# A change to a kernel

A Trainium2 kernel in Tile for eight cores. Each change is traced through the code before it is run; then its result is given, and at the end why.

## The inputs

From the reference program:

~~~python
D_MODEL = 1024
BATCH = 1
SEQ = 1024
DEPTH = 1
GRID_W = 64
D_MIX = D_MODEL
D_ATTN = D_MIX // 2
D_FOUR = D_MIX - D_ATTN
N_HEADS_A = 8
HEAD_DIM = D_ATTN // N_HEADS_A
WIN_H = 8
WIN_W = 16
N_FOUR_GROUPS = 8
FOUR_GROUP_DIM = D_FOUR // N_FOUR_GROUPS
D_PROJ = 3 * D_ATTN + D_FOUR
N_EXPERT_GROUPS = 4
EXPERTS_PER_GROUP = 8
N_EXPERTS = N_EXPERT_GROUPS * EXPERTS_PER_GROUP
TOP_K_FINE = 2
D_EXPERT = D_MODEL // 4
RMS_EPS = 1e-6
kernel_name = "hymba_natten_fnet_hiermoe_encoder"
_drawn_inputs = setup_float32
def setup_float32(seed: int = 0) -> dict:
    key = jax.random.key(0)
    ks = jax.random.split(key, 18)
    f32 = jnp.float32
    nrm = lambda k, shape, s: jax.random.normal(k, shape, f32) * s
    gain = lambda k, shape: 1.0 + 0.05 * jax.random.normal(k, shape, f32)
    return {
        "x": jax.random.normal(ks[0], (BATCH, SEQ, D_MODEL), f32),
        "norm_mix": gain(ks[1], (DEPTH, D_MODEL)),
        "w_in": nrm(ks[2], (DEPTH, D_MODEL, D_PROJ), D_MODEL ** -0.5),
        "rpb": nrm(ks[3], (DEPTH, N_HEADS_A, 2 * WIN_H - 1, 2 * WIN_W - 1), 0.5),
        "w_four": nrm(ks[4], (DEPTH, N_FOUR_GROUPS, FOUR_GROUP_DIM, FOUR_GROUP_DIM), FOUR_GROUP_DIM ** -0.5),
        "b_four": nrm(ks[5], (DEPTH, D_FOUR), 0.02),
        "g_attn_out": gain(ks[6], (DEPTH, D_ATTN)),
        "g_four_out": gain(ks[7], (DEPTH, D_FOUR)),
        "w_out": nrm(ks[8], (DEPTH, D_MIX, D_MODEL), D_MIX ** -0.5),
        "norm_moe": gain(ks[9], (DEPTH, D_MODEL)),
        "w_router_coarse": nrm(ks[10], (DEPTH, D_MODEL, N_EXPERT_GROUPS), D_MODEL ** -0.5),
        "b_router_coarse": nrm(ks[11], (DEPTH, N_EXPERT_GROUPS), 0.01),
        "w_router_fine": nrm(ks[12], (DEPTH, D_MODEL, N_EXPERTS), D_MODEL ** -0.5),
        "b_router_fine": nrm(ks[13], (DEPTH, N_EXPERTS), 0.01),
        "w_gate": nrm(ks[14], (DEPTH, N_EXPERTS, D_MODEL, D_EXPERT), D_MODEL ** -0.5),
        "w_up": nrm(ks[15], (DEPTH, N_EXPERTS, D_MODEL, D_EXPERT), D_MODEL ** -0.5),
        "w_down": nrm(ks[16], (DEPTH, N_EXPERTS, D_EXPERT, D_MODEL), D_EXPERT ** -0.5),
        "norm_final": gain(ks[17], (D_MODEL,)),
    }
def setup_float32(seed=0):
    import zlib
    import numpy as np
    out = dict(_drawn_inputs(seed))
    spreads = {}
    factors = {'b_router_coarse': 13.188, 'b_router_fine': 4.128}
    for name, (base, spread) in spreads.items():
        noise = np.random.default_rng([zlib.crc32(name.encode()), seed]).standard_normal(out[name].shape)
        drawn = base * np.exp(spread * noise) if base else spread * noise
        out[name] = __import__('jax').numpy.asarray(drawn.astype(out[name].dtype))
    for name, factor in factors.items():
        out[name] = (out[name] * factor).astype(out[name].dtype)
    return out
def setup_inputs():
    return {k: jnp.asarray(v).astype(jnp.bfloat16) for k, v in setup_float32(0).items()}
~~~

## The kernel

This version passes the check below.

~~~python
import contextlib
import numpy as np
import ml_dtypes
import concourse.bass as bass
import concourse.tile as tile
from concourse import mybir
F32 = mybir.dt.float32
BF = mybir.dt.bfloat16
U32 = mybir.dt.uint32
OP = mybir.AluOpType
AF = mybir.ActivationFunctionType
AX = mybir.AxisListType
CORES = ("core_a", "core_b", "hbm")
GROUPS = [list(range(8))]
EPS = 1e-6
NEG = -1.0e30
def input_shard_spec():
    return {
        "rpb": (None, CORES, None, None),
        "w_four": (None, CORES, None, None),
        "b_four": (None, CORES),
        "w_gate": (None, CORES, None, None),
        "w_up": (None, CORES, None, None),
        "w_down": (None, CORES, None, None),
    }
def _consts():
    bf = ml_dtypes.bfloat16
    p = np.arange(128)
    ident = np.eye(128)
    flip = np.zeros((128, 128))
    for h in range(2):
        for i in range(64):
            flip[64 * h + i, 64 * h + 63 - i] = 1.0
    upper = (p[:, None] < p[None, :]).astype(float)
    ones = np.ones((128, 128))
    slots = np.tile(np.arange(1, 129)[None, :], (128, 1))
    q = 63 - (p % 64)
    cs = np.clip(q - 8, 0, 48)
    kc = np.arange(64)
    mask = np.where((kc[None] >= cs[:, None]) & (kc[None] < cs[:, None] + 16), 0.0, NEG)
    c = np.arange(64)
    ang = 2 * np.pi * ((c[:, None] * c[None]) % 64) / 64
    ch = np.zeros((128, 128))
    ch[:64, :64] = np.cos(ang) / 8
    ch[:64, 64:] = np.sin(ang) / 8
    alt = np.zeros((128, 1024))
    alt[0] = np.where(np.arange(1024) % 2 == 0, 1.0, -1.0) / 32
    alt[1] = 1.0
    tw = np.zeros((128, 8, 4, 7))
    tw[..., 0] = p[:, None, None]
    tw[..., 1] = 128.0 * np.arange(8)[None, :, None] - 4096.0
    tw[..., 4] = 1.0
    early = np.concatenate([ident, ones, flip, mask, ch], axis=1).astype(bf)
    late = np.concatenate([alt, upper, slots, tw.reshape(128, -1)], axis=1).astype(bf)
    t = np.arange(512)
    k = np.arange(513)
    ang = 2 * np.pi * ((t[:, None] * k[None]) % 1024) / 1024
    dft = np.stack([np.cos(ang) / 32, -np.sin(ang) / 32])
    dft = dft.reshape(2, 4, 128, 513).transpose(2, 0, 1, 3).reshape(128, -1).astype(bf)
    io = np.zeros((128, 2), np.float32)
    io[:, 0] = p
    io[:, 1] = -p
    return early, late, dft, io
def kernel(tc, ins, outs):
    nc = tc.nc
    early_np, late_np, dft_np, io_np = _consts()
    cd = [nc.inline_tensor(a, name=n) for a, n in
          ((early_np, "early"), (late_np, "late"), (dft_np, "dft"), (io_np, "iotas"))]
    E = mybir.EngineType
    with contextlib.ExitStack() as st:
        st.enter_context(tc.manual_schedule(engines={E.PE, E.DVE, E.Activation, E.SP}))
        _body(tc, nc, ins, outs[0], st, cd)
def _body(tc, nc, ins, out, st, cd):
    V, S, G, T, SY = nc.vector, nc.scalar, nc.gpsimd, nc.tensor, nc.sync
    early_d, late_d, dft_d, io_d = cd
    sb = st.enter_context(tc.tile_pool(name="sb", bufs=1))
    wk = st.enter_context(tc.tile_pool(name="wk", bufs=2))
    ps = st.enter_context(tc.tile_pool(name="ps", bufs=5, space=bass.MemoryType.PSUM))
    pt = st.enter_context(tc.tile_pool(name="pt", bufs=3, space=bass.MemoryType.PSUM))
    dr = st.enter_context(tc.tile_pool(name="dr", bufs=1, space=bass.MemoryType.DRAM))
    def mm():
        return ps.tile([128, 512], F32, name="mm", tag="mm")
    def tp():
        return pt.tile([128, 1024], BF, name="tp", tag="tp")
    def after(ins_, dep):
        tc.add_manual_dep(ins_.ins, dep.ins.name,
                          mybir.DependencyInfo(mybir.DependencyClass.Sync, mybir.DependencyReason.DATA),
                          reason="paced load")
    early = sb.tile([128, early_d.shape[1]], BF, name="earlyt")
    xa = sb.tile([128, 8, 1024], BF, name="xa", tag="xa")
    wi = sb.tile([128, 8, 4, 64], BF, name="wi")
    gmix = sb.tile([128, 8], BF, name="gmix")
    x2 = ins["x"][0]
    def load_x(q, i):
        q.dma_start(out=xa[:, i, :], in_=x2[i * 128 : (i + 1) * 128, :])
    S.dma_start(out=early[:], in_=early_d[:, :])
    load_x(SY, 0)
    S.dma_start(out=gmix[:], in_=ins["norm_mix"][0, :].rearrange("(p k) -> p k", k=8))
    load_x(SY, 1)
    load_x(S, 2)
    load_x(SY, 3)
    pid = SY.partition_id()
    for b in range(4):
        SY.dma_start(
            out=wi[:, :, b, :],
            in_=ins["w_in"][0, :, bass.ds(pid * 64 + b * 512, 64)].rearrange("(p k) c -> p k c", k=8),
        )
    for i in range(4, 8):
        load_x(SY, i)
    ident, ones, flip = early[:, 0:128], early[:, 128:256], early[:, 256:384]
    mask, chd = early[:, 384:448], early[:, 448:576]
    half = sb.tile([128, 8], F32, name="half")
    G.memset(half[:], -0.5)
    rp = sb.tile([15, 160], BF, name="rp")
    G.memset(rp[:], 0.0)
    G.dma_start(out=rp[:, 64:95], in_=ins["rpb"][0, 0])
    rp_d = dr.tile([15, 160], BF, name="rp_d")
    G.dma_start(out=rp_d[:, :], in_=rp[:])
    bt = sb.tile([128, 15, 64], BF, name="bt")
    full = rp_d[:, :]
    toep = bass.AP(tensor=full.tensor, offset=full.offset + 16, ap=[[1, 64], [160, 15], [1, 64]])
    wf = sb.tile([64, 64], BF, name="wf")
    G.dma_start(out=wf[:], in_=ins["w_four"][0, 0])
    ab2 = sb.tile([2, 64], BF, name="ab2")
    G.dma_start(out=ab2[1:2, :], in_=ins["b_four"][:, :])
    G.dma_start(out=bt[0:64], in_=toep)
    G.dma_start(out=bt[64:128], in_=toep)
    dft = sb.tile([128, 2, 4, 1024], BF, name="dftt", tag="dftt")
    SY.dma_start(out=dft[:, :, :, 0:513].rearrange("p a i k -> p (a i) k"),
                 in_=dft_d[:, :].rearrange("p (i k) -> p i k", k=513))
    late = sb.tile([128, late_d.shape[1]], BF, name="latet")
    SY.dma_start(out=late[:], in_=late_d[:, :])
    ga = sb.tile([128, 2, 4], BF, name="ga")
    SY.dma_start(out=ga[:, 0, :], in_=ins["g_attn_out"][0, :].rearrange("(p k) -> p k", k=4))
    SY.dma_start(out=ga[:, 1, :], in_=ins["g_four_out"][0, :].rearrange("(p k) -> p k", k=4))
    wo = sb.tile([128, 2, 4, 1024], BF, name="wo")
    for a in (1, 0):
        SY.dma_start(out=wo[:, a], in_=ins["w_out"][0, a * 512 : a * 512 + 512, :].rearrange("(p k) d -> p k d", k=4))
    alt, upper, slots = late[:, 0:1024], late[:, 1024:1152], late[:, 1152:1280]
    tw = late[:, 1280:1504].rearrange("p (r e c) -> p r e c", r=8, e=4)
    xo = sb.tile([128, 1024], BF, name="xo")
    SY.dma_start(out=xo[:], in_=ins["x"][0, bass.ds(pid * 128, 128), :])
    gmoe = sb.tile([128, 1024], BF, name="gmoe")
    SY.dma_start(out=gmoe[:], in_=ins["norm_moe"][0:1, :].to_broadcast([128, 1024]))
    wr = sb.tile([128, 8, 40], BF, name="wr")
    G.memset(wr[:], 0.0)
    SY.dma_start(out=wr[:, :, 0:4], in_=ins["w_router_coarse"][0].rearrange("(p k) c -> p k c", k=8))
    SY.dma_start(out=wr[:, :, 8:40], in_=ins["w_router_fine"][0].rearrange("(p k) c -> p k c", k=8))
    br = sb.tile([128, 40], BF, name="br")
    G.memset(br[:], NEG)
    SY.dma_start(out=br[:, 0:4], in_=ins["b_router_coarse"][0:1, :].to_broadcast([128, 4]))
    SY.dma_start(out=br[:, 8:40], in_=ins["b_router_fine"][0:1, :].to_broadcast([128, 32]))
    io = sb.tile([128, 2], F32, name="io")
    SY.dma_start(out=io[:], in_=io_d[:, :])
    gfin = sb.tile([128, 1024], BF, name="gfin")
    wgu = sb.tile([128, 4, 8, 2, 256], BF, name="wgu")
    wd = sb.tile([128, 4, 2, 1024], BF, name="wd")
    hg_d = dr.tile([1024, 1024], BF, name="hg_d")
    y_d = dr.tile([4224, 1024], BF, name="y_d")
    zero = sb.tile([128, 1024], BF, name="zero")
    xe = [sb.tile([128, 1024], BF, name=f"xe{e}") for e in range(4)]
    def load_expert(e, dep):
        a = SY.dma_start(out=wgu[:, e, :, 0, :], in_=ins["w_gate"][0, e].rearrange("(p k) f -> p k f", k=8))
        if dep is not None:
            after(a, dep)
        SY.dma_start(out=wgu[:, e, :, 1, :], in_=ins["w_up"][0, e].rearrange("(p k) f -> p k f", k=8))
        SY.dma_start(out=wd[:, e], in_=ins["w_down"][0, e].rearrange("(p k) d -> p k d", k=2))
    gmf = sb.tile([128, 8], F32, name="gmf")
    V.tensor_copy(out=gmf[:], in_=gmix[:])
    pm = mm()
    T.matmul(pm[64:128, 0:64], lhsT=chd[0:64, 0:64], rhs=wf[:], start=True, stop=True)
    T.matmul(pm[64:128, 64:128], lhsT=chd[0:64, 64:128], rhs=wf[:], start=True, stop=True)
    mx = sb.tile([128, 128], BF, name="mx")
    my = sb.tile([128, 128], BF, name="my")
    xT = sb.tile([128, 8, 1024], BF, name="xT", tag="xT")
    ss = sb.tile([128, 8], F32, name="ss")
    ws = sb.tile([128, 8, 256], BF, name="ws")
    rstd = sb.tile([128, 8], F32, name="rstd")
    rb = sb.tile([128, 1024], F32, name="rb")
    qT = sb.tile([64, 1024], BF, name="qT")
    kT = sb.tile([64, 1024], BF, name="kT")
    vu = sb.tile([128, 1024], BF, name="vu")
    ur = sb.tile([128, 1025], BF, name="ur")
    G.memset(ur[:, 0:1], 0.0)
    ve = sb.tile([128, 8, 64], BF, name="ve")
    vo = sb.tile([128, 8, 64], BF, name="vo")
    ms = sb.tile([128, 8], F32, name="ms")
    def transpose_x(i):
        t = tp()
        for k in range(8):
            T.transpose(t[:, k * 128 : (k + 1) * 128], xa[:, i, bass.ds(k, 128, step=8)], ident)
        V.tensor_copy(out=xT[:, :, i * 128 : (i + 1) * 128], in_=t[:].rearrange("p (k t) -> p k t", k=8))
        junk = wk.tile([128, 1024], BF, name="junk", tag="junk")
        S.activation(junk[:], xa[:, i, :], AF.Square, accum_out=ss[:, i : i + 1])
    def row_scale(h):
        c4 = slice(4 * h, 4 * h + 4)
        hs = slice(512 * h, 512 * h + 512)
        V.tensor_scalar(ms[:, c4], ss[:, c4], 1.0 / 1024, EPS, op0=OP.mult, op1=OP.add)
        G.tensor_tensor(rstd[:, c4], ms[:, c4], half[:, 0:4], op=OP.pow)
        pr = mm()
        for i in range(4):
            dg = wk.tile([128, 128], BF, name="dg", tag="dg")
            V.tensor_scalar(dg[:], ident, rstd[:, 4 * h + i : 4 * h + i + 1], None, op0=OP.mult)
            T.matmul(pr[:, i * 128 : (i + 1) * 128], lhsT=ones, rhs=dg[:], start=True, stop=True)
        S.copy(out=rb[:, hs], in_=pr[:])
    def project(h, c0):
        p_ = mm()
        hs = slice(512 * h, 512 * h + 512)
        for k in range(8):
            T.matmul(p_[:], lhsT=ws[:, k, c0 : c0 + 128], rhs=xT[:, k, hs], start=k == 0, stop=k == 7)
        return p_
    def put_qk(h, pq):
        hs = slice(512 * h, 512 * h + 512)
        V.tensor_tensor(qT[:, hs], pq[0:64, :], rb[0:64, hs], op=OP.mult)
        V.scalar_tensor_tensor(kT[:, hs], pq[64:128, :], 0.125, rb[64:128, hs], op0=OP.mult, op1=OP.mult)
    def put_vu(h, pv):
        hs = slice(512 * h, 512 * h + 512)
        V.tensor_tensor(vu[:, hs], pv[:], rb[:, hs], op=OP.mult)
        one = vu[64:128, 512 * h + 511 : 512 * h + 512]
        back = bass.AP(tensor=one.tensor, offset=one.offset, ap=[list(one.ap[0]), [-1, 512]])
        G.tensor_copy(out=ur[64:128, 513 - 512 * h : 1025 - 512 * h], in_=back)
    def v_tiles(dst, first, n, shift):
        p1 = mm()
        for i in range(n):
            T.matmul(p1[:, i * 64 : (i + 1) * 64],
                     lhsT=vu[0:64, shift + (first + i) * 128 : shift + (first + i + 1) * 128],
                     rhs=ident[0:64, 0:64], start=True, stop=True)
        S.copy(out=dst[:, first : first + n], in_=p1[:, 0 : n * 64].rearrange("p (i c) -> p i c", i=n))
    for i in range(4):
        transpose_x(i)
    for k in range(8):
        V.tensor_scalar(ws[:, k, :], wi[:, k].rearrange("p b c -> p (b c)"), gmf[:, k : k + 1], None, op0=OP.mult)
    V.tensor_copy(out=mx[64:128, :], in_=pm[64:128, 0:128])
    V.tensor_copy(out=my[64:128, 0:64], in_=pm[64:128, 0:64])
    V.tensor_scalar(my[64:128, 64:128], pm[64:128, 64:128], -1.0, None, op0=OP.mult)
    V.tensor_tensor(bt[:], bt[:], mask.unsqueeze(1).to_broadcast([128, 15, 64]), op=OP.add)
    pq0 = project(0, 0)
    transpose_x(4)
    row_scale(0)
    pv0 = project(0, 128)
    put_qk(0, pq0)
    transpose_x(5)
    put_vu(0, pv0)
    transpose_x(6)
    transpose_x(7)
    v_tiles(ve, 0, 4, 0)
    pq1 = project(1, 0)
    row_scale(1)
    pv1 = project(1, 128)
    put_qk(1, pq1)
    put_vu(1, pv1)
    for a in range(2):
        one = dft[:, a, :, 511:512]
        src = bass.AP(tensor=one.tensor, offset=one.offset, ap=[list(one.ap[0]), list(one.ap[1]), [-1, 511]])
        G.tensor_copy(out=dft[:, a, :, 513:1024], in_=src)
    G.memset(zero[:], 0.0)
    gaf = sb.tile([128, 8], F32, name="gaf")
    G.tensor_copy(out=gaf[:], in_=ga[:].rearrange("p a k -> p (a k)"))
    fs = sb.tile([128, 8, 64], BF, name="fs")
    fr = sb.tile([128, 8, 64], BF, name="fr")
    os_ = sb.tile([128, 8, 64], BF, name="os_")
    orr = sb.tile([128, 8, 64], BF, name="orr")
    abt = sb.tile([128, 4, 128], BF, name="abt")
    fo = {}
    def fourier_in():
        pa = mm()
        for i in range(4):
            T.matmul(pa[:, i * 128 : (i + 1) * 128], lhsT=vu[64:128, i * 128 : (i + 1) * 128],
                     rhs=mx[64:128, :], start=True, stop=False)
            T.matmul(pa[:, i * 128 : (i + 1) * 128], lhsT=ur[64:128, i * 128 : (i + 1) * 128],
                     rhs=my[64:128, :], start=False, stop=True)
        S.copy(out=abt[:], in_=pa[:].rearrange("p (i c) -> p i c", i=4))
        p5 = mm()
        T.matmul(p5[0:1, 0:64], lhsT=vu[64:128, 512:513], rhs=mx[64:128, 0:64], start=True, stop=True)
        V.tensor_copy(out=ab2[0:1, :], in_=p5[0:1, 0:64])
    def fourier_out(js):
        if "py" not in fo:
            fo["py"] = mm()
            fo["bn"] = sb.tile([128, 4, 64], BF, name="bn")
        py = fo["py"]
        for j in js:
            o64 = py[:, j * 64 : (j + 1) * 64]
            cols = slice(128 * j, 128 * j + 128)
            for i in range(4):
                T.matmul(o64, lhsT=dft[:, 0, i, cols], rhs=abt[:, i, 0:64], start=i == 0, stop=False)
                T.matmul(o64, lhsT=dft[:, 1, i, cols], rhs=abt[:, i, 64:128] if j < 4 else fo["bn"][:, i, :],
                         start=False, stop=False)
            T.matmul(o64, lhsT=alt[0:2, j * 128 : (j + 1) * 128], rhs=ab2[:], start=False, stop=True)
    stash = {}
    def scores(j):
        re, ro = 2 * j, 2 * j + 1
        se, so = min(max(re - 4, 0), 8), min(max(ro - 4, 0), 8)
        de, do = se - re + 7, so - ro + 7
        sc = mm()
        for h, (r, s0, d0) in enumerate(((re, se, de), (ro, so, do))):
            hp = slice(64 * h, 64 * h + 64)
            T.matmul(sc[hp, :], lhsT=flip[0:64, 0:64], rhs=bt[0:64, d0 : d0 + 8, :], start=True, stop=False)
        for h, (r, s0, d0) in enumerate(((re, se, de), (ro, so, do))):
            hp = slice(64 * h, 64 * h + 64)
            T.matmul(sc[hp, :], lhsT=qT[:, r * 64 : r * 64 + 64], rhs=kT[:, s0 * 64 : s0 * 64 + 512],
                     start=False, stop=True)
        nm = wk.tile([128, 1], F32, name="nm", tag="nm")
        V.tensor_reduce(nm[:], sc[:], axis=AX.X, op=OP.max, negate=True)
        pr_ = wk.tile([128, 512], BF, name="prb", tag="prb")
        rs = wk.tile([128, 1], F32, name="rs", tag="rs")
        S.activation(pr_[:], sc[:], AF.Exp, bias=nm[:], accum_out=rs[:])
        stash[j] = (pr_, rs, se, so)
    def weights_t(j):
        pr_, rs, se, so = stash[j]
        t = tp()
        for k in range(4):
            T.transpose(t[:, k * 128 : (k + 1) * 128], pr_[:, k * 128 : (k + 1) * 128], ident)
        ri = wk.tile([128, 1], F32, name="ri", tag="ri")
        V.reciprocal(out=ri[:], in_=rs[:])
        pT = wk.tile([128, 512], BF, name="pT", tag="pT")
        if j % 2 == 0:
            V.tensor_copy(out=pT[:], in_=t[:, 0:512])
        else:
            S.copy(out=pT[:], in_=t[:, 0:512])
        stash[j] = (pT, ri, se, so)
    def values(j):
        pT, ri, se, so = stash[j]
        po = mm()
        for k in range(4):
            for h, s0 in ((0, se), (1, so)):
                vt = ve[:, s0 // 2 + k] if s0 % 2 == 0 else vo[:, s0 // 2 + k]
                T.matmul(po[64 * h : 64 * h + 64, 0:64], lhsT=pT[:, k * 128 + 64 * h : k * 128 + 64 * h + 64],
                         rhs=vt, start=k == 0, stop=k == 3)
        return V.tensor_scalar(os_[:, j, :], po[:, 0:64], ri[:], None, op0=OP.mult)
    rr = sb.tile([128, 2], F32, name="rr")
    rq = sb.tile([128, 2], F32, name="rq")
    hh = sb.tile([128, 1024], F32, name="hh")
    hb = sb.tile([128, 1024], F32, name="hb")
    hg = sb.tile([128, 1024], BF, name="hg")
    h2 = sb.tile([128, 4], F32, name="h2")
    def out_proj(a, src, dst, base, tail=None):
        flat = src[:].rearrange("p r c -> p (r c)")
        t = tp()
        for k in range(4):
            T.transpose(t[:, k * 128 : (k + 1) * 128], flat[:, bass.ds(k, 128, step=4)], ident)
        mT = wk.tile([128, 512], BF, name="mT", tag="mT")
        V.tensor_copy(out=mT[:], in_=t[:, 0:512])
        junk = wk.tile([128, 1024], BF, name="junk", tag="junk")
        S.activation(junk[:, 0:512], flat, AF.Square, accum_out=rr[:, a : a + 1])
        V.tensor_scalar(rr[:, a : a + 1], rr[:, a : a + 1], 1.0 / 512, EPS, op0=OP.mult, op1=OP.add)
        G.tensor_tensor(rq[:, a : a + 1], rr[:, a : a + 1], half[:, 0:1], op=OP.pow)
        for n in range(2):
            p_ = mm()
            ns = slice(n * 512, (n + 1) * 512)
            for k in range(4):
                T.matmul(p_[:], lhsT=mT[:, k * 128 : (k + 1) * 128], rhs=wo[:, a, k, ns], start=k == 0, stop=k == 3)
            V.scalar_tensor_tensor(dst[:, ns], p_[:], rq[:, a : a + 1], base[:, ns], op0=OP.mult, op1=OP.add)
            if tail is not None:
                tail(n, ns)
    cm = tc.collective(replica_groups=GROUPS, shared_outs=[fr[:], orr[:]], sems=2)
    cc = cm.__enter__()
    def send(o_, i_, sem, **pat):
        inc = cc.remote_dma_broadcast_einops(o_, i_, remote_sem=sem, **pat)
        cc.wait_inc(sem, inc, acquire=[o_])
    scores(0)
    v_tiles(ve, 4, 4, 0)
    v_tiles(vo, 0, 7, 64)
    fourier_in()
    fo["py"] = mm()
    fo["bn"] = sb.tile([128, 4, 64], BF, name="bn")
    V.tensor_scalar(fo["bn"][:], abt[:, :, 64:128], -1.0, None, op0=OP.mult)
    last = None
    for step in range(1, 10):
        if step < 8:
            scores(step)
        if step <= 8:
            weights_t(step - 1)
        if step >= 2:
            last = values(step - 2)
            if step in (3, 6):
                load_expert(step // 3 - 1, last)
        if step <= 4:
            fourier_out((2 * step - 2, 2 * step - 1))
        if step == 4:
            S.copy(out=fs[:], in_=fo["py"][:].rearrange("p (i c) -> p i c", i=8))
            send(fr[:], fs[:], cc.sems[0], rearrange="R p S f -> S p R f")
        if 2 <= step <= 9:
            c = 4 + (step - 2) if step < 6 else step - 6
            V.tensor_scalar(wo[:, c // 4, c % 4, :], wo[:, c // 4, c % 4, :], gaf[:, c : c + 1], None, op0=OP.mult)
        if step == 8:
            out_proj(1, fr, hb, xo)
    send(orr[:], os_[:], cc.sems[1], rearrange="R p S f -> S p R f")
    cm.__exit__(None, None, None)
    w5s = sb.tile([128, 8, 5], F32, name="w5s")
    w5 = sb.tile([128, 8, 5], F32, name="w5")
    cm = tc.collective(replica_groups=GROUPS, shared_outs=[hg_d[:, :], w5[:]], sems=2)
    cc = cm.__enter__()
    def tail(n, ns):
        V.tensor_tensor(hg[:, ns], hh[:, ns], gmoe[:, ns], op=OP.mult)
        junk = wk.tile([128, 1024], BF, name="junk", tag="junk")
        S.activation(junk[:, 0:512], hh[:, ns], AF.Square, accum_out=h2[:, n : n + 1])
    out_proj(0, orr, hh, hb, tail)
    load_expert(2, None)
    send(hg_d[:, :], hg[:], cc.sems[0], repeat="R p f -> S (R p) f")
    t = tp()
    for k in range(8):
        T.transpose(t[:, k * 128 : (k + 1) * 128], hg[:, bass.ds(k, 128, step=8)], ident)
    hT = sb.tile([128, 1024], BF, name="hT")
    V.tensor_tensor(h2[:, 2:3], h2[:, 0:1], h2[:, 1:2], op=OP.add)
    V.tensor_scalar(h2[:, 2:3], h2[:, 2:3], 1.0 / 1024, EPS, op0=OP.mult, op1=OP.add)
    G.tensor_tensor(h2[:, 3:4], h2[:, 2:3], half[:, 0:1], op=OP.pow)
    V.tensor_copy(out=hT[:, 0:512], in_=t[:, 0:512])
    S.copy(out=hT[:, 512:1024], in_=t[:, 512:1024])
    pl = mm()
    for k in range(8):
        T.matmul(pl[:, 0:40], lhsT=hT[:, k * 128 : (k + 1) * 128], rhs=wr[:, k, :], start=k == 0, stop=k == 7)
    lg = sb.tile([128, 40], F32, name="lg")
    V.scalar_tensor_tensor(lg[:], pl[:, 0:40], h2[:, 3:4], br[:], op0=OP.mult, op1=OP.add)
    sm = sb.tile([128, 16], F32, name="sm")
    fm = sb.tile([128, 4, 8], F32, name="fm")
    fe = sb.tile([128, 32], F32, name="fe")
    f8 = sb.tile([128, 8], F32, name="f8")
    V.tensor_reduce(sm[:, 0:1], lg[:, 0:4], axis=AX.X, op=OP.max, negate=True)
    S.activation(sm[:, 4:8], lg[:, 0:4], AF.Exp, bias=sm[:, 0:1], accum_out=sm[:, 1:2])
    V.tensor_scalar(sm[:, 8:12], lg[:, 0:4], sm[:, 0:1], 0.0, op0=OP.add, op1=OP.is_lt)
    V.scalar_tensor_tensor(fm[:], sm[:, 8:12].unsqueeze(2).to_broadcast([128, 4, 8]), NEG,
                           lg[:, 8:40].rearrange("p (g e) -> p g e", g=4), op0=OP.mult, op1=OP.add)
    fmf = fm[:].rearrange("p g e -> p (g e)")
    V.max(out=f8[:], in_=fmf)
    V.tensor_scalar(sm[:, 2:3], f8[:, 0:1], -1.0, None, op0=OP.mult)
    S.activation(fe[:], fmf, AF.Exp, bias=sm[:, 2:3])
    V.scalar_tensor_tensor(fe[:], fmf, f8[:, 1:2], fe[:], op0=OP.is_ge, op1=OP.mult, accum_out=sm[:, 3:4])
    V.tensor_tensor(sm[:, 12:13], sm[:, 3:4], sm[:, 1:2], op=OP.mult)
    V.reciprocal(out=sm[:, 13:14], in_=sm[:, 12:13])
    V.tensor_scalar(w5s[:, :, 0:4], fe[:].rearrange("p (s e) -> p s e", s=8), sm[:, 13:14], None, op0=OP.mult)
    V.tensor_copy(out=w5s[:, :, 4:5], in_=h2[:, 3:4].unsqueeze(1).to_broadcast([128, 8, 1]))
    send(w5[:], w5s[:], cc.sems[1], rearrange="R p S f -> S p R f")
    cm.__exit__(None, None, None)
    yq = sb.tile([128, 8, 1024], BF, name="yq", tag="xa")
    og = sb.tile([128, 8, 1024], BF, name="og", tag="xT")
    for e in range(4):
        G.memset(xe[e][:], 0.0)
    load_expert(3, None)
    for i in range(8):
        SY.dma_start(out=y_d[i * 128 : (i + 1) * 128, :], in_=zero[:])
    SY.dma_start(out=gfin[:], in_=ins["norm_final"][:].unsqueeze(0).to_broadcast([128, 1024]))
    w4 = w5[:, :, 0:4]
    mb = sb.tile([128, 8, 4], BF, name="mb")
    mbf = mb[:].rearrange("p r e -> p (r e)")
    V.tensor_scalar(mb[:], w4, 0.0, None, op0=OP.is_gt)
    pp_ = mm()
    T.matmul(pp_[:, 0:32], lhsT=upper, rhs=mbf, start=True, stop=False)
    for s in range(1, 8):
        T.matmul(pp_[:, 4 * s : 32], lhsT=ones, rhs=mbf[:, 0 : 32 - 4 * s], start=False, stop=s == 7)
    tws = sb.tile([128, 8, 4, 7], BF, name="tws")
    V.tensor_copy(out=tws[:], in_=tw)
    V.tensor_copy(out=tws[:, :, :, 2], in_=w4)
    V.tensor_tensor(tws[:, :, :, 3], w4, tws[:, :, :, 2], op=OP.subtract)
    rb5 = w5[:, :, 4:5].to_broadcast([128, 8, 4])
    V.tensor_copy(out=tws[:, :, :, 5], in_=rb5)
    V.tensor_tensor(tws[:, :, :, 6], rb5, tws[:, :, :, 5], op=OP.subtract)
    pos = sb.tile([128, 32], F32, name="pos")
    V.scalar_tensor_tensor(pos[:], pp_[:, 0:32], 1.0, mbf, op0=OP.add, op1=OP.mult)
    oh = sb.tile([128, 32, 128], BF, name="oh", tag="dftt")
    igf = sb.tile([128, 4], F32, name="igf")
    ig = sb.tile([128, 4], U32, name="ig")
    isc = sb.tile([128, 4], U32, name="isc")
    isf = sb.tile([128, 4], F32, name="isf")
    sv = sb.tile([128, 4, 2], F32, name="sv")
    for e in range(4):
        px = mm()
        for r in range(8):
            c = r * 4 + e
            V.tensor_scalar(oh[:, c, :], slots, pos[:, c : c + 1], None, op0=OP.is_equal)
            T.matmul(px[:, 0:7], lhsT=oh[:, c, :], rhs=tws[:, r, e, :], start=r == 0, stop=r == 7)
        ec = slice(e, e + 1)
        sl = wk.tile([128, 7], F32, name="sl", tag="sl")
        V.tensor_copy(out=sl[:], in_=px[:, 0:7])
        V.scalar_tensor_tensor(ig[:, ec], sl[:, 0:1], 4096.0, sl[:, 1:2], op0=OP.add, op1=OP.add)
        G.indirect_dma_start(
            out=xe[e][:], out_offset=None, in_=hg_d[:, :],
            in_offset=bass.IndirectOffsetOnAxis(ap=ig[:, ec], axis=0),
            bounds_check=1023, oob_is_err=False,
        )
        V.scalar_tensor_tensor(igf[:, ec], sl[:, 0:1], 4096.0, sl[:, 1:2], op0=OP.add, op1=OP.add)
        V.scalar_tensor_tensor(isf[:, ec], sl[:, 4:5], io[:, 1:2], igf[:, ec], op0=OP.mult, op1=OP.add)
        V.tensor_scalar(isc[:, ec], isf[:, ec], io[:, 0:1], None, op0=OP.add)
        V.tensor_tensor(sv[:, e, 1:2], sl[:, 5:6], sl[:, 6:7], op=OP.add)
        V.tensor_tensor(sv[:, e, 0:1], sl[:, 2:3], sl[:, 3:4], op=OP.add)
        V.tensor_tensor(sv[:, e, 0:1], sv[:, e, 0:1], sv[:, e, 1:2], op=OP.mult)
    ex = {}
    def gather_t(e):
        t = tp()
        for k in range(8):
            T.transpose(t[:, k * 128 : (k + 1) * 128], xe[e][:, bass.ds(k, 128, step=8)], ident)
        xeT = wk.tile([128, 1024], BF, name="xeT", tag="xeT")
        V.tensor_copy(out=xeT[:, 0:512], in_=t[:, 0:512])
        S.copy(out=xeT[:, 512:1024], in_=t[:, 512:1024])
        ex[e] = xeT
    def gate_up(e):
        xeT = ex[e]
        pg = mm()
        for k in range(8):
            T.matmul(pg[:], lhsT=xeT[:, k * 128 : (k + 1) * 128],
                     rhs=wgu[:, e, k].rearrange("p a f -> p (a f)"), start=k == 0, stop=k == 7)
        sg = wk.tile([128, 256], F32, name="sg", tag="sg")
        S.activation(sg[:], pg[:, 0:256], AF.Silu, scale=sv[:, e, 1:2])
        hd = wk.tile([128, 256], BF, name="hd", tag="hd")
        V.scalar_tensor_tensor(hd[:], pg[:, 256:512], sv[:, e, 0:1], sg[:], op0=OP.mult, op1=OP.mult)
        ex[e] = hd
    def down(e):
        hd = ex[e]
        t2 = tp()
        for k in range(2):
            T.transpose(t2[:, k * 128 : (k + 1) * 128], hd[:, bass.ds(k, 128, step=2)], ident)
        hdT = wk.tile([128, 256], BF, name="hdT", tag="hdT")
        V.tensor_copy(out=hdT[:], in_=t2[:, 0:256])
        ye = wk.tile([128, 1024], BF, name="ye", tag="ye")
        for n in range(2):
            py_ = mm()
            for k in range(2):
                T.matmul(py_[:], lhsT=hdT[:, k * 128 : (k + 1) * 128],
                         rhs=wd[:, e, k, n * 512 : (n + 1) * 512], start=k == 0, stop=k == 1)
            if n == 0:
                V.tensor_copy(out=ye[:, 0:512], in_=py_[:])
            else:
                S.copy(out=ye[:, 512:1024], in_=py_[:])
        G.indirect_dma_start(
            out=y_d[:, :], out_offset=bass.IndirectOffsetOnAxis(ap=isc[:, e : e + 1], axis=0),
            in_=ye[:], in_offset=None, compute_op=OP.add,
        )
    gather_t(0)
    gate_up(0)
    for e in range(4):
        if e < 3:
            gather_t(e + 1)
            gate_up(e + 1)
        down(e)
    cm = tc.collective(replica_groups=GROUPS, shared_outs=[yq[:], og[:]], sems=6)
    cc = cm.__enter__()
    NQ = 4
    W = 1024 // NQ
    for c in range(NQ):
        cs_ = slice(c * W, (c + 1) * W)
        send(yq[:, :, cs_], y_d[0:1024, cs_], cc.sems[c], rearrange="R (S p) f -> S p R f")
    h3 = sb.tile([128, 8], F32, name="h3")
    zg = sb.tile([128, 1024], F32, name="zg")
    for c in range(NQ):
        cs_ = slice(c * W, (c + 1) * W)
        pz = mm()
        for r in range(8):
            T.matmul(pz[:, 0:W], lhsT=ident, rhs=yq[:, r, cs_], start=r == 0, stop=r == 7)
        V.tensor_tensor(hh[:, cs_], hh[:, cs_], pz[:, 0:W], op=OP.add)
        junk = wk.tile([128, 1024], BF, name="junk", tag="junk")
        S.activation(junk[:, 0:W], hh[:, cs_], AF.Square, accum_out=h3[:, c : c + 1])
        V.tensor_tensor(zg[:, cs_], hh[:, cs_], gfin[:, cs_], op=OP.mult)
    V.tensor_reduce(h3[:, 4:5], h3[:, 0:NQ], axis=AX.X, op=OP.add)
    V.tensor_scalar(h3[:, 4:5], h3[:, 4:5], 1.0 / 1024, EPS, op0=OP.mult, op1=OP.add)
    G.tensor_tensor(h3[:, 5:6], h3[:, 4:5], half[:, 0:1], op=OP.pow)
    of = sb.tile([128, 1024], BF, name="of")
    ot = out[0].rearrange("(r p) d -> p r d", p=128)
    V.tensor_scalar(of[:, 0:512], zg[:, 0:512], h3[:, 5:6], None, op0=OP.mult)
    S.activation(of[:, 512:1024], zg[:, 512:1024], AF.Copy, scale=h3[:, 5:6])
    for n in range(2):
        ns = slice(n * 512, (n + 1) * 512)
        send(og[:, :, ns], of[:, ns], cc.sems[4 + n], repeat="R p f -> S p R f")
        SY.dma_start(out=ot[:, :, ns], in_=og[:, :, ns])
    cm.__exit__(None, None, None)
~~~

## The check

Each version is built for the chip and then run in the instruction-level simulator with its race detector on. The run must end, and the outputs must be finite and agree with the reference within bounds. A version can fail by a data race, a semaphore race, a deadlock, NaN or inf, wrong values, a read of memory that it has not written, or a refusal by the build. The simulator fills memory that was never written with NaN and refuses most reads of bytes that still belong to an earlier tile. Tile gives a tile its slot at its first write; tiles of one tag take their slots in the order in which the code first writes them, while other ready work may be reordered; a deadlock over slots is found when the kernel is built. The race detector takes semaphore waits and drains, with what follows from them, as order. Queue order serves between TensorE's matmuls and transposes, except in the row-tile case below; on another engine it does not order a compute instruction's write after an earlier compute instruction's read, whatever the distance. It also counts as data races, when nothing orders them, two engines on one PSUM bank and 32-partition quadrant, reads included; two matmuls from different row tiles of one tiling mode into one bank and quadrant; and two Pool instructions in which different Q7 cores both read or both write the same 16 partitions, the cores being counted from each operand's start partition. A wait on an engine's compute instruction covers its earlier compute instructions. Most reads of SBUF or PSUM bytes last written under another tensor's name are refused, padding included.

## Change 1, to the kernel above

~~~diff
--- before.py
+++ after.py
@@ -4,6 +4,12 @@
 import concourse.bass as bass
 import concourse.tile as tile
 from concourse import mybir
+from concourse.libnrt import (
+    TRN2_NUM_CORES_PER_NODE,
+    PhysicalAddress,
+    get_dma_mask_from_physical,
+    logical_to_physical_core_id,
+)
 F32 = mybir.dt.float32
 BF = mybir.dt.bfloat16
 U32 = mybir.dt.uint32
@@ -61,6 +67,28 @@
     io[:, 0] = p
     io[:, 1] = -p
     return early, late, dft, io
+def _route(phys, logical, node_id):
+    dst = logical_to_physical_core_id(logical - logical % 8, node_id, trn_type="TRN2")
+    return dst, get_dma_mask_from_physical(phys, dst)
+def _routes_alike():
+    return all(
+        logical_to_physical_core_id(g, 0, trn_type="TRN2") == logical_to_physical_core_id(g, 1, trn_type="TRN2")
+        for g in range(TRN2_NUM_CORES_PER_NODE)
+    )
+def _gather_on_first(tc, cc, pieces):
+    n = TRN2_NUM_CORES_PER_NODE if _routes_alike() else 4 * TRN2_NUM_CORES_PER_NODE
+    total = sum(
+        bin(_route(logical_to_physical_core_id(r, 0, trn_type="TRN2"), r, 0)[1]).count("1") for r in range(1, 8)
+    )
+    for arm in tc.SwitchCoreId([mybir.EngineType.Pool], n=n):
+        rank = arm.logical % 8
+        dst, mask = _route(arm.pa.phys, arm.logical, arm.node_id_4)
+        pa = PhysicalAddress.from_phys(dst)
+        for o_, i_, sem in pieces:
+            if rank == 0:
+                cc.wait_inc(sem, total, acquire=[o_])
+            else:
+                cc.remote_dma(o_[:, rank, :], i_, remote_sem=sem, pid=pa.pnc, routing_id=pa.rid, dma_engine_mask=mask)
 def kernel(tc, ins, outs):
     nc = tc.nc
     early_np, late_np, dft_np, io_np = _consts()
@@ -116,15 +144,14 @@
     G.dma_start(out=rp[:, 64:95], in_=ins["rpb"][0, 0])
     rp_d = dr.tile([15, 160], BF, name="rp_d")
     G.dma_start(out=rp_d[:, :], in_=rp[:])
-    bt = sb.tile([128, 15, 64], BF, name="bt")
+    bt = sb.tile([64, 15, 64], BF, name="bt")
     full = rp_d[:, :]
     toep = bass.AP(tensor=full.tensor, offset=full.offset + 16, ap=[[1, 64], [160, 15], [1, 64]])
     wf = sb.tile([64, 64], BF, name="wf")
     G.dma_start(out=wf[:], in_=ins["w_four"][0, 0])
     ab2 = sb.tile([2, 64], BF, name="ab2")
     G.dma_start(out=ab2[1:2, :], in_=ins["b_four"][:, :])
-    G.dma_start(out=bt[0:64], in_=toep)
-    G.dma_start(out=bt[64:128], in_=toep)
+    G.dma_start(out=bt[:], in_=toep)
     dft = sb.tile([128, 2, 4, 1024], BF, name="dftt", tag="dftt")
     SY.dma_start(out=dft[:, :, :, 0:513].rearrange("p a i k -> p (a i) k"),
                  in_=dft_d[:, :].rearrange("p (i k) -> p i k", k=513))
@@ -165,6 +192,12 @@
             after(a, dep)
         SY.dma_start(out=wgu[:, e, :, 1, :], in_=ins["w_up"][0, e].rearrange("(p k) f -> p k f", k=8))
         SY.dma_start(out=wd[:, e], in_=ins["w_down"][0, e].rearrange("(p k) d -> p k d", k=2))
+    for e in range(4):
+        load_expert(e, None)
+    G.memset(zero[:], 0.0)
+    SY.dma_start(out=gfin[:], in_=ins["norm_final"][:].unsqueeze(0).to_broadcast([128, 1024]))
+    for i in range(8):
+        SY.dma_start(out=y_d[i * 128 : (i + 1) * 128, :], in_=zero[:])
     gmf = sb.tile([128, 8], F32, name="gmf")
     V.tensor_copy(out=gmf[:], in_=gmix[:])
     pm = mm()
@@ -233,7 +266,6 @@
     V.tensor_copy(out=mx[64:128, :], in_=pm[64:128, 0:128])
     V.tensor_copy(out=my[64:128, 0:64], in_=pm[64:128, 0:64])
     V.tensor_scalar(my[64:128, 64:128], pm[64:128, 64:128], -1.0, None, op0=OP.mult)
-    V.tensor_tensor(bt[:], bt[:], mask.unsqueeze(1).to_broadcast([128, 15, 64]), op=OP.add)
     pq0 = project(0, 0)
     transpose_x(4)
     row_scale(0)
@@ -241,6 +273,7 @@
     put_qk(0, pq0)
     transpose_x(5)
     put_vu(0, pv0)
+    V.tensor_tensor(bt[:], bt[:], mask[0:64].unsqueeze(1).to_broadcast([64, 15, 64]), op=OP.add)
     transpose_x(6)
     transpose_x(7)
     v_tiles(ve, 0, 4, 0)
@@ -253,7 +286,6 @@
         one = dft[:, a, :, 511:512]
         src = bass.AP(tensor=one.tensor, offset=one.offset, ap=[list(one.ap[0]), list(one.ap[1]), [-1, 511]])
         G.tensor_copy(out=dft[:, a, :, 513:1024], in_=src)
-    G.memset(zero[:], 0.0)
     gaf = sb.tile([128, 8], F32, name="gaf")
     G.tensor_copy(out=gaf[:], in_=ga[:].rearrange("p a k -> p (a k)"))
     fs = sb.tile([128, 8, 64], BF, name="fs")
@@ -294,7 +326,7 @@
         sc = mm()
         for h, (r, s0, d0) in enumerate(((re, se, de), (ro, so, do))):
             hp = slice(64 * h, 64 * h + 64)
-            T.matmul(sc[hp, :], lhsT=flip[0:64, 0:64], rhs=bt[0:64, d0 : d0 + 8, :], start=True, stop=False)
+            T.matmul(sc[hp, :], lhsT=flip[0:64, 0:64], rhs=bt[:, d0 : d0 + 8, :], start=True, stop=False)
         for h, (r, s0, d0) in enumerate(((re, se, de), (ro, so, do))):
             hp = slice(64 * h, 64 * h + 64)
             T.matmul(sc[hp, :], lhsT=qT[:, r * 64 : r * 64 + 64], rhs=kT[:, s0 * 64 : s0 * 64 + 512],
@@ -372,8 +404,6 @@
             weights_t(step - 1)
         if step >= 2:
             last = values(step - 2)
-            if step in (3, 6):
-                load_expert(step // 3 - 1, last)
         if step <= 4:
             fourier_out((2 * step - 2, 2 * step - 1))
         if step == 4:
@@ -395,7 +425,6 @@
         junk = wk.tile([128, 1024], BF, name="junk", tag="junk")
         S.activation(junk[:, 0:512], hh[:, ns], AF.Square, accum_out=h2[:, n : n + 1])
     out_proj(0, orr, hh, hb, tail)
-    load_expert(2, None)
     send(hg_d[:, :], hg[:], cc.sems[0], repeat="R p f -> S (R p) f")
     t = tp()
     for k in range(8):
@@ -435,10 +464,6 @@
     og = sb.tile([128, 8, 1024], BF, name="og", tag="xT")
     for e in range(4):
         G.memset(xe[e][:], 0.0)
-    load_expert(3, None)
-    for i in range(8):
-        SY.dma_start(out=y_d[i * 128 : (i + 1) * 128, :], in_=zero[:])
-    SY.dma_start(out=gfin[:], in_=ins["norm_final"][:].unsqueeze(0).to_broadcast([128, 1024]))
     w4 = w5[:, :, 0:4]
     mb = sb.tile([128, 8, 4], BF, name="mb")
     mbf = mb[:].rearrange("p r e -> p (r e)")
@@ -462,7 +487,7 @@
     isc = sb.tile([128, 4], U32, name="isc")
     isf = sb.tile([128, 4], F32, name="isf")
     sv = sb.tile([128, 4, 2], F32, name="sv")
-    for e in range(4):
+    def slot_list(e):
         px = mm()
         for r in range(8):
             c = r * 4 + e
@@ -483,7 +508,7 @@
         V.tensor_tensor(sv[:, e, 1:2], sl[:, 5:6], sl[:, 6:7], op=OP.add)
         V.tensor_tensor(sv[:, e, 0:1], sl[:, 2:3], sl[:, 3:4], op=OP.add)
         V.tensor_tensor(sv[:, e, 0:1], sv[:, e, 0:1], sv[:, e, 1:2], op=OP.mult)
-    ex = {}
+    ex, hx = {}, {}
     def gather_t(e):
         t = tp()
         for k in range(8):
@@ -502,9 +527,9 @@
         S.activation(sg[:], pg[:, 0:256], AF.Silu, scale=sv[:, e, 1:2])
         hd = wk.tile([128, 256], BF, name="hd", tag="hd")
         V.scalar_tensor_tensor(hd[:], pg[:, 256:512], sv[:, e, 0:1], sg[:], op0=OP.mult, op1=OP.mult)
-        ex[e] = hd
+        hx[e] = hd
     def down(e):
-        hd = ex[e]
+        hd = hx[e]
         t2 = tp()
         for k in range(2):
             T.transpose(t2[:, k * 128 : (k + 1) * 128], hd[:, bass.ds(k, 128, step=2)], ident)
@@ -524,13 +549,22 @@
             out=y_d[:, :], out_offset=bass.IndirectOffsetOnAxis(ap=isc[:, e : e + 1], axis=0),
             in_=ye[:], in_offset=None, compute_op=OP.add,
         )
+    slot_list(0)
+    slot_list(1)
+    slot_list(2)
     gather_t(0)
+    slot_list(3)
+    gather_t(1)
     gate_up(0)
-    for e in range(4):
-        if e < 3:
-            gather_t(e + 1)
-            gate_up(e + 1)
-        down(e)
+    gather_t(2)
+    gate_up(1)
+    down(0)
+    gather_t(3)
+    gate_up(2)
+    down(1)
+    gate_up(3)
+    down(2)
+    down(3)
     cm = tc.collective(replica_groups=GROUPS, shared_outs=[yq[:], og[:]], sems=6)
     cc = cm.__enter__()
     NQ = 4
@@ -556,8 +590,9 @@
     ot = out[0].rearrange("(r p) d -> p r d", p=128)
     V.tensor_scalar(of[:, 0:512], zg[:, 0:512], h3[:, 5:6], None, op0=OP.mult)
     S.activation(of[:, 512:1024], zg[:, 512:1024], AF.Copy, scale=h3[:, 5:6])
-    for n in range(2):
-        ns = slice(n * 512, (n + 1) * 512)
-        send(og[:, :, ns], of[:, ns], cc.sems[4 + n], repeat="R p f -> S p R f")
-        SY.dma_start(out=ot[:, :, ns], in_=og[:, :, ns])
+    halves = [slice(n * 512, (n + 1) * 512) for n in range(2)]
+    _gather_on_first(tc, cc, [(og[:, :, ns], of[:, ns], cc.sems[4 + n]) for n, ns in enumerate(halves)])
+    for ns in halves:
+        SY.dma_start(out=ot[:, 0, ns], in_=of[:, ns])
+        SY.dma_start(out=ot[:, 1:8, ns], in_=og[:, 1:8, ns])
     cm.__exit__(None, None, None)
~~~

### Trace

1. Hunks in order.
- Imports from `concourse.libnrt`, and helpers `_route`, `_routes_alike`, `_gather_on_first`: a Pool switch on core id, one wait or one remote DMA per piece.
- `bt` shrinks from 128 to 64 partitions, with one `toep` load instead of two.
- All four `load_expert` calls, the memset of `zero`, the `gfin` load and the eight `y_d` zero stores move ahead of `gmf`; their later copies go.
- The mask add on `bt` moves after `put_vu(0, pv0)` and takes `mask[0:64]`.
- `scores` uses `bt[:, d0 : d0 + 8, :]`.
- The expert loop becomes `slot_list(e)` calls interleaved with `gather_t`, `gate_up`, `down`; `hd` moves to a dict `hx`.
- The final broadcast into `og` becomes a gather on rank 0, followed by stores from `of` and `og`.

2. `bt`. Does anything still need partitions 64-127? The readers are the mask add and `rhs=bt[:, d0 : d0 + 8, :]`. The old matmul already took `bt[0:64, ...]`, and both halves use `flip[0:64, 0:64]`. For j=0, re=0, se=0, de=7 gives rows 7..14. For j=7, ro=15, so=8, do=0 gives rows 0..7. The extent is 15, so both fit. The contraction is 64 partitions on both operands. The mask add runs on VectorE before `scores(0)` in code order. `mask[0:64]` broadcasts to [64, 15, 64], and both inputs start at partition 0. Every byte read comes from `G.dma_start(out=bt[:], in_=toep)`. Closed.

3. Early loads. `wgu`, `wd`, `gfin` and `zero` have their own tags in the `sb` pool, so no earlier tile's bytes are taken. The tiles are the same size, and `bt` keeps its 1920 bytes per partition, so space does not grow. SP is manually ordered: could it stall on something behind itself? The only data wait among the moved entries is `y_d` stores on `G.memset(zero[:], 0.0)`. That Pool write needs nothing from later SP entries. The dropped `after(a, last)` dependency only paced a load. The later `indirect_dma_start` with `compute_op=OP.add` touches `y_d` through Tile, which tracks the write-after-write; the distance between them only grows.

4. Expert order and slots. Tag `xeT` has two slots:
- `gather_t(0)` and `gather_t(1)` take them.
- `gather_t(2)` reuses the first; its last reader, `gate_up(0)`, is coded before it.
- `gather_t(3)` reuses the second, after `gate_up(1)`.

Tag `hd` has two slots:
- `gate_up(0)` and `gate_up(1)` fill them.
- `down(0)` precedes `gate_up(2)`, and `down(1)` precedes `gate_up(3)`.

Tag `sl` has two slots, and each list ends its own use before the second list after it. No first write waits on a reader coded later.

5. The dict. With `ex[e] = hd` the old code replaced `xeT`; now `hx[e]` holds it, and `down(e)` reads `hx[e]` after `gate_up(e)` in all four cases. `gather_t(0)` sits before `slot_list(3)`: PE transposes wait for the gather into `xe[0]`, whose index `ig` comes from `slot_list(0)`. That chain does not touch list 3. PSUM tag `mm` has five buffers, and each `px` is drained by the copy to `sl`. `px` sums r=0..7, with start at 0 and stop at 7, unchanged.

6. The gather, on rank 0. `rank = arm.logical % 8` is 0, so the arm runs `cc.wait_inc(sem, total, acquire=[o_])` for two pieces. `total` sums mask bit counts for r=1..7. Whether the remote DMA posts exactly one increment per masked engine is inside `cc.remote_dma`, which is not printed. Columns `og[:, 1:8, 0:512]` and `og[:, 1:8, 512:1024]` receive the seven peers' rows. Row 0 is never sent, and the output uses `of` for it: `SY.dma_start(out=ot[:, 0, ns], in_=of[:, ns])`. On this core each byte read from `og` has a writer.

7. The gather, on rank 3. The arm runs `cc.remote_dma(o_[:, rank, :], i_, ...)` with `pid=pa.pnc`, where `pa` is built from `dst`, the physical core of logical minus logical % 8. So the write of `og[:, 3, ns]` lands in rank 0's SBUF. Does anything write rank 3's own `og`? Another rank also addresses only rank 0. The old `send(og[:, :, ns], ...)` reached every core and is gone, together with its wait on ranks 1-7. So on ranks 1 to 7 no write to `og` arrives at all.

8. Is that `og` read there? The loop `for ns in halves` lies outside the switch, so all eight cores issue `SY.dma_start(out=ot[:, 1:8, ns], in_=og[:, 1:8, ns])`. On rank 3 it reads 7 x 512 bf16 per partition from `og`. What bytes are these? `og = sb.tile([128, 8, 1024], BF, name="og", tag="xT")` with `bufs=1` sits on `xT`'s slot. `xT` was written in full by `transpose_x(0)` to `transpose_x(7)`, through `xT[:, :, i * 128 : (i + 1) * 128]`. Nothing between writes that slot under the name `og` on this core. Tile accepts the read; the local bytes nevertheless remain those of `xT`. The check refuses most reads of bytes last written under another tensor's name.

9. Could a rule spare ranks 1-7? `shared_outs=[yq[:], og[:]]` only declares the tiles in the printed lines; whether entry to the collective marks bytes as written is not shown. If the read were allowed, rank 3's `ot` would hold its own `of` at row block 0 and old `xT` values in blocks 1..7, which is wrong on that core. That matters only if outputs beyond the first core are compared, and the printed check does not say which are.

10. Operand legality. The remote DMA moves SBUF to SBUF from Pool's arm; source `of[:, ns]` and destination slice are both [128, 512] bf16. `of` is written by VectorE and ScalarE before. `ot[:, 1:8, ns]` matches `og[:, 1:8, ns]` as [128, 7, 512]. No semaphore is waited on outside rank 0, so ranks 1-7 do not hang on the missing broadcast.

11. Weighing. The reordering, the half-size `bt` and the early loads hold. The fault is the store from `og[:, 1:8, ns]` on ranks 1-7, whose bytes were last written as `xT`; it is met on every schedule at the kernel's tail, before any output comparison. Uncertain remain the unseen increment count and any marking done by the collective. The forecast is a refused read of another tile's data, with wrong values on the other cores next.

Verdict before the run: it reads memory that it has not written, or goes out of bounds (chance of passing: 30 in 100).

### Result

The version read memory that it had not written, or went out of bounds.

~~~text
concourse.bass_interp.WorkerFailure: Worker process crashed during simulation: 2 (exit code 1), 3 (exit code 1), 4 (exit code 1), 5 (exit code 1), 6 (exit code 1), 8 (exit code 1)
Worker 2 raised RuntimeError: Attempt to read data for sbuf tensor og_878 (id: 131) accessed memory that's potentially conflicting with
- xT_206 (line 208, id: 35)
(The other workers' errors are in this exception's `raised`, and on stderr.)
~~~

## Why change 1 failed

Another version passed the same check. Against the failing version:

~~~diff
--- before.py
+++ after.py
@@ -592,7 +592,8 @@
     S.activation(of[:, 512:1024], zg[:, 512:1024], AF.Copy, scale=h3[:, 5:6])
     halves = [slice(n * 512, (n + 1) * 512) for n in range(2)]
     _gather_on_first(tc, cc, [(og[:, :, ns], of[:, ns], cc.sems[4 + n]) for n, ns in enumerate(halves)])
-    for ns in halves:
-        SY.dma_start(out=ot[:, 0, ns], in_=of[:, ns])
-        SY.dma_start(out=ot[:, 1:8, ns], in_=og[:, 1:8, ns])
     cm.__exit__(None, None, None)
+    with tc.If(pid == 0):
+        for ns in halves:
+            SY.dma_start(out=ot[:, 0, ns], in_=of[:, ns])
+            SY.dma_start(out=ot[:, 1:8, ns], in_=og[:, 1:8, ns])
~~~

The deciding rule comes from the check and the message: most reads of SBUF bytes last written under another tensor's name are refused, and this store's read of `og` is one of them. `_gather_on_first` replaces the broadcast `send(og[:, :, ns], of[:, ns], ...)`. For ranks 1 to 7 it calls `cc.remote_dma(o_[:, rank, :], i_, ...)` with `pa` built from `dst`, the first core of the eight, so only rank 0's `og` is filled.

The loop after the switch still runs on every core: `SY.dma_start(out=ot[:, 1:8, ns], in_=og[:, 1:8, ns])`. On the other seven cores that slot, shared through `tag="xT"` with `bufs=1`, still holds what `transpose_x` wrote. The message names that pair: `og_878` against `xT_206`. A wait cannot help, because those cores receive no bytes. In the earlier kernel the broadcast wrote all eight rows on every core, and `cc.wait_inc` with `acquire=[o_]` held the store.

The repair puts both stores under `with tc.If(pid == 0):`, so only the core with data reads `og`. That cures the stale read. On a chip the seven cores would store old `xT` values in row blocks 1 to 7 of their output, while rank 0's would likely be right (not run). Whether those seven outputs are used is not printed.

The trace in hindsight. The forecast was right, and by the true cause: steps 7 and 8 follow the single destination `dst` to the unguarded store on ranks 1 to 7 and name `xT` as the old owner.

Step 10 is false in "No semaphore is waited on outside rank 0": the join after the switch pads the other arms up to rank 0's total, so later reads of `og` wait there for the padded count; they do not hang because of that padding.

Steps 6 and 9 rested on unseen lines. The result settles step 9's doubt: entering the collective does not mark `og` as written. The later pass leaves no sign of a wrong increment count (step 6). Step 9's wrong output on ranks 1 to 7 is absent from the passing version, which stores nothing there.

To carry over. When a broadcast to all cores becomes a gather on one core, check that every later read of the destination buffer is confined to that core, above all where the buffer reuses another tile's slot.
